# A change to a kernel

A Trainium2 kernel in raw Bass. Each change is traced through the code before it is run; then its result is given, and at the end why.

## The inputs

From the reference program:

~~~python
D_MODEL = 1024
BATCH = 1
SEQ = 256
DEPTH = 2
DEC_BATCH = 8
DEC_SEQ = 4
PAST_LEN = 2048
PAGE_SIZE = 128
N_BRANCH = 4
BRANCH_WIDTH = D_MODEL // N_BRANCH
EPS = 1e-6
GLA_HEADS = 4
GLA_HEAD_K = BRANCH_WIDTH // GLA_HEADS // 2
GLA_HEAD_V = BRANCH_WIDTH // GLA_HEADS
GLA_GATE_RANK = 16
GLA_GATE_TAU = 16.0
GLA_CHUNK = 32
MLA_HEADS = 4
MLA_NOPE_DIM = 64
MLA_ROPE_DIM = 32
MLA_V_DIM = BRANCH_WIDTH // MLA_HEADS
MLA_Q_LORA = 256
MLA_KV_LORA = 128
ROPE_THETA = 10000.0
Q_BLOCK = 128
RWKV_HEADS = 4
RWKV_HEAD = BRANCH_WIDTH // RWKV_HEADS
RWKV_DECAY_LORA = 64
RWKV_A_LORA = 64
RWKV_GATE_LORA = 128
RWKV_LN_EPS = 64e-5
MLSTM_HEADS = 4
MLSTM_HEAD_QK = BRANCH_WIDTH // MLSTM_HEADS
MLSTM_HEAD_V = BRANCH_WIDTH // MLSTM_HEADS
MLSTM_CHUNK = 64
MEM_LEN = 256
CA_HEADS = 4
CA_HEAD_DIM = D_MODEL // CA_HEADS
D_FF = 2816
CONV_W = 3
GLA_SIZES = (GLA_HEADS * GLA_HEAD_K, GLA_HEADS * GLA_HEAD_K, GLA_HEADS * GLA_HEAD_V, GLA_GATE_RANK, GLA_HEADS * GLA_HEAD_V)
~~~

The reference program's inputs, by name, type and shape:

~~~text
x_prompt: float32 [1, 256, 1024]
x_sample: float32 [8, 4, 1024]
mem_prompt: float32 [1, 256, 1024]
cache_ckv: float32 [2, 160, 128, 128]
cache_kpe: float32 [2, 160, 128, 32]
page_table: int32 [8, 16]
cache_mem_k: float32 [2, 8, 256, 4, 256]
cache_mem_v: float32 [2, 8, 256, 4, 256]
state_gla: float32 [2, 8, 4, 32, 64]
state_rwkv: float32 [2, 8, 4, 64, 64]
state_rwkv_shift: float32 [2, 8, 1024]
state_mlstm_c: float32 [2, 8, 4, 64, 64]
state_mlstm_n: float32 [2, 8, 4, 64]
state_mlstm_m: float32 [2, 8, 4]
state_conv: float32 [2, 8, 2, 2816]
norm_pre_mix: float32 [2, 1024]
norm_post_mix: float32 [2, 1024]
norm_pre_ca: float32 [2, 1024]
norm_post_ca: float32 [2, 1024]
norm_pre_ffn: float32 [2, 1024]
norm_post_ffn: float32 [2, 1024]
w_in: float32 [2, 1024, 7352]
gla_w_gate2: float32 [2, 16, 128]
gla_b_gate: float32 [2, 128]
gla_norm: float32 [2, 64]
mla_norm_q: float32 [2, 256]
mla_norm_kv: float32 [2, 128]
mla_w_uq: float32 [2, 256, 384]
mla_w_uk: float32 [2, 4, 128, 64]
mla_w_uv: float32 [2, 4, 128, 64]
rwkv_mu: float32 [2, 1024]
rwkv_w0: float32 [2, 256]
rwkv_w2: float32 [2, 64, 256]
rwkv_a0: float32 [2, 256]
rwkv_a2: float32 [2, 64, 256]
rwkv_g2: float32 [2, 128, 256]
rwkv_k_k: float32 [2, 256]
rwkv_k_a: float32 [2, 256]
rwkv_r_k: float32 [2, 4, 64]
rwkv_ln_w: float32 [2, 256]
rwkv_ln_b: float32 [2, 256]
mlstm_i_bias: float32 [2, 4]
mlstm_f_bias: float32 [2, 4]
mlstm_norm: float32 [2, 256]
w_branch: float32 [2, 4, 256, 1024]
w_out: float32 [2, 1024, 1024]
ca_norm_mem: float32 [2, 1024]
ca_w_q: float32 [2, 1024, 1024]
ca_w_k: float32 [2, 1024, 1024]
ca_w_v: float32 [2, 1024, 1024]
ca_w_o: float32 [2, 1024, 1024]
ffn_w_up: float32 [2, 1024, 5632]
ffn_conv_w: float32 [2, 3, 2816]
ffn_conv_b: float32 [2, 2816]
ffn_w_down: float32 [2, 2816, 1024]
~~~

## The kernel

This version passes the check below. Parts that the changes do not touch are left out, as marked.

~~~python
from contextlib import ExitStack
import numpy as np
import concourse.bass as bass
from concourse import mybir
F32 = mybir.dt.float32
I32 = mybir.dt.int32
ALU = mybir.AluOpType
ACT = mybir.ActivationFunctionType
AX = mybir.AxisListType
P = 128
D = 1024
KD = D // P
L = 2
TP, NB, TS = 256, 8, 4
NS = NB * TS
N = TP + NS
PAGES, PAGE = 16, 128
KV_SLOTS = 4
# ... lines 19 to 22 left out
MEM = 256
CH = 64
NCH = TP // CH
TT = [(0, 128), (128, 128), (256, NS)]
EXT = 1 + TP + NB * (1 + TS)
EXC = 2 + TP + NB * (2 + TS)
NEG = -1e30
DECAY = float(np.exp(-0.5))
SCALE_MLA = 96.0 ** -0.5
SCALE_CA = 256.0 ** -0.5
# ... lines 33 to 46 left out
    _v += _n
NMAT = _v
# ... lines 49 to 55 stand in the diff
NCON = _v
SLOT = 16
RING = 5
GEMM_BANKS = 4
def plan():
    tiles, at = [], 0
    def add(stage, index, n, reader, hold=False):
        nonlocal at
        tiles.append((stage, index, at, n, reader))
        if not hold:
            at += n
# ... lines 67 to 77 left out
    for half in range(2):
# ... lines 79 to 99 left out
STAGES = {
# ... lines 101 to 105 left out
                     "post_ffn_done"),
    "gla_tensor": ("gla_z", "gla_turned", "gla_att", "gla_ds", "gla_o", "gla_ss"),
# ... lines 108 to 114 stand in the diff
    "mlstm_scalar": ("ml_log", "ml_exp", "ml_sq", "ml_r"),
    "mlstm_vector": ("ml_abs", "ml_rows", "ml_gw", "ml_k", "ml_h", "ml_c", "ml_state", "ml_done"),
# ... lines 117 to 122 left out
def program(nc, t_in, t_out):
    with ExitStack() as ctx:
# ... lines 125 to 127 left out
        def S(name):
            name = SERIES.get(name, name)
            if name not in sems:
                sems[name] = ctx.enter_context(nc.semaphore(name))
            return sems[name]
        def at(name, n=1):
            return S(name), n + PLACE.get(name, 0)
# ... lines 135 to 139 left out
        X = sb("x_residual", [P, KD, N])
        H = sb("h_normed", [P, KD, N])
        O = sb("o_branches", [P, KD, N])
        SQ = sb("squares", [P, KD, N])
# ... lines 144 to 150 left out
        ps = ctx.enter_context(nc.psum_tensor("banks", [P, 8, 512], F32))
        def carve(word, *shape):
            n = int(np.prod(shape))
            assert word + n <= WORK, (word, n)
            a = work[:, word:word + n]
            if len(shape) == 2:
                a = a.rearrange("p (a b) -> p a b", a=shape[0])
            elif len(shape) == 3:
                a = a.rearrange("p (a b c) -> p a b c", a=shape[0], b=shape[1])
            return a, word + n
        def C(name, n=None, rows=P, r0=0):
            n = {"ident": P, "ones": P}.get(name, 1) if n is None else n
            return con[r0:r0 + rows, CON[name]:CON[name] + n]
# ... lines 164 to 167 left out
        ident = C("ident")
        eps, eps_r, one = C("eps"), C("eps_r"), C("one")
        kv, kr, w0 = [], [], 0
# ... lines 171 to 176 left out
        g_t1, w0 = carve(g0, N)
        g_t2, w0 = carve(w0, N)
        g_t3, w0 = carve(w0, N)
        g_cum, w0 = carve(w0, N)
        g_eb, w0 = carve(w0, N)
        g_enb, w0 = carve(w0, N)
        g_ebe, w0 = carve(w0, N)
        g_q, w0 = carve(w0, N)
        g_k, w0 = carve(w0, N)
        g_ke, w0 = carve(w0, N)
        g_ktok, w0 = carve(w0, 3, P)
        g_att, w0 = carve(w0, 3, 512)
        sqf = SQ[:, :, :].rearrange("p a b -> p (a b)")
        g_vb = sqf[:, 0:4 * NB * 64].rearrange("p (h n) -> p h n", h=4)
        g_st, w0 = carve(w0, NCH + 1, 64)
        g_ra, w0 = carve(w0, 2, N)
        g_s0, w0 = carve(w0, NB, 64)
        g_s1, _ = carve(g0, NB, 64)
        m_cqn, w0 = carve(g0, 2, N)
        m_qn, w0 = carve(w0, 2, N)
        m_rr, w0 = carve(w0, 2, N)
        m_ta, w0 = carve(w0, N)
        m_tb, w0 = carve(w0, N)
        m_kt, _ = carve(g0, 4, 512)
        m_ck, w0 = carve(w0, N)
        m_cktok, w0 = carve(w0, 3, P)
# ... lines 203 to 223 stand in the diff
        l_ie, w0 = carve(w0, EXT)
        l_me, w0 = carve(w0, EXT)
        l_b, w0 = carve(w0, N)
        l_nm, w0 = carve(w0, N)
        l_g, w0 = carve(w0, N)
        L_WE, L_EM, L_WI, L_SO = 0, N, 2 * N, 2 * N + NS
        l_rows, w0 = carve(w0, 2 * N + NS + NB)
        l_mo, w0 = carve(w0, 1 + NB)
        l_m0, w0 = carve(w0, NB)
        l_gw, w0 = carve(w0, 24)
        l_kw, w0 = carve(w0, 3, 256)
        l_w, w0 = carve(w0, 4, 416)
        l_vb, w0 = carve(w0, 4, NB * 64)
        l_c0, w0 = carve(w0, 2, NB * 64)
        l_n0, w0 = carve(w0, 2, NB)
        l_nbc, w0 = carve(w0, 2, NB, 64)
        l_so, w0 = carve(w0, 2, NB)
        l_qw, w0 = carve(w0, 2, NS)
        l_den, w0 = carve(w0, 2, N)
        l_h, w0 = carve(w0, 2, N)
        l_r, w0 = carve(w0, 2, N)
        l_cp, w0 = carve(w0, 2, 64)
        l_np, w0 = carve(w0, 2)
        r_tw, w0 = carve(0, N)
        r_sg, w0 = carve(w0, N)
        r_s, w0 = carve(w0, 2, N)
        r_a, w0 = carve(w0, 2, N)
        r_g, w0 = carve(w0, 2, N)
        r_kk, w0 = carve(w0, 2, N)
        r_t, w0 = carve(w0, 2, N)
        r_cs, w0 = carve(w0, 2, N)
        r_csx, w0 = carve(w0, 2, N)
        r_cse, w0 = carve(w0, 2, N)
        r_rk, w0 = carve(w0, 2, N)
        r_al, w0 = carve(w0, 2, N)
        r_be, w0 = carve(w0, 2, N)
        r_ka, w0 = carve(w0, 2, N)
        r_rh, w0 = carve(w0, 2, N)
        r_bo, w0 = carve(w0, 2, N)
        r_d = work[:, w0 - 5 * 2 * N:w0 - 5 * 2 * N + 8 * (EXT - 1)].rearrange("p (a b) -> p a b", a=8)
        r_tok, w0 = carve(w0, 4, 256)
        r_at, w0 = carve(w0, 4, P)
        r_tm, w0 = carve(w0, 4, P)
        r_tt, w0 = carve(w0, 4, P)
        r_x, w0 = carve(w0, 4, P)
        r_off, w0 = carve(w0, 4, P)
        r_bt, w0 = carve(w0, 4, P)
        r_rb, w0 = carve(w0, 4, P)
        r_rkm, w0 = carve(w0, 4, P)
        r_bv, w0 = carve(w0, 256)
        r_gt, w0 = carve(w0, 2, P)
        r_u, w0 = carve(w0, 256)
        r_st, w0 = carve(w0, 2, 64)
        r_s0, w0 = carve(w0, 2, NB * 64)
# ... lines 278 to 281 left out
        c_mem, w0 = carve(0, KD, MEM)
        c_mkt, w0 = carve(w0, KD, MEM)
        c_mv, w0 = carve(w0, 2, D)
        c_kv = []
# ... lines 286 to 299 stand in the diff
        f_s, w0 = carve(w0, KF, 2 * NB)
        f_o, w0 = carve(w0, KF, 2 * (1 + NB))
        def per_batch(ap, n):
            return ap.rearrange("p (b t) -> p b t", t=n)
        def smp(ap):
            return per_batch(ap[:, TP:N], TS)
# ... lines 306 to 326 left out
        def dma(eng, name, dst, src):
            dq[name] = dq.get(name, 0) + 16
            eng.dma_start(dst, src).then_inc(S(name), 16)
        with nc.Block() as block:
            @block.sync
            def _(sp):
                sp.dma_start(con[:, :], t_in["const"]).then_inc(S("load_once"), 16)
                sp.dma_start(X[:, :, :], t_in["x"]).then_inc(S("load_once"), 16)
                sp.dma_start(pages[:, :], t_in["pages"]).then_inc(S("load_once"), 16)
                sp.wait_ge(*at("load_once", 48))
        with nc.Fori(0, L) as layer:
# ... lines 338 to 347 left out
            with nc.Block() as block:
                @block.sync
                def _(sp):
                    def slot(s):
                        if s >= RING:
                            sp.wait_ge(*at("gemm_done", slot_done(s - RING)))
                        src = t_in["w"][bass.ds(layer, 1), s].rearrange("o p a -> (o p) a")
# ... lines 355 to 361 stand in the diff
                            full = S(f"kv_full{b % KV_SLOTS}")
                            src = t_in["pool_ckv"][bass.ds(layer, 1), bass.ds(page, 1)].rearrange("o g p a -> (o g p) a")
                            sp.dma_start(kv[b % KV_SLOTS][:, p, :], src).then_inc(full, 16)
                            src = t_in["pool_kpe"][bass.ds(layer, 1), bass.ds(page, 1)].rearrange("o g p a -> (o g p) a")
                            r = slice(32 * (p % 4), 32 * (p % 4) + 32)
                            sp.dma_start(kr[b % KV_SLOTS][r, p // 4, :], src).then_inc(full, 16)
# ... lines 368 to 379 left out
                def _(pool):
# ... lines 381 to 411 left out
                    for i in range(2 * NB):
                        if i >= 4:
                            pool.wait_ge(*at("ca_ss_s", i - 3) if i < 4 + NB else at("ca_o_s", i - 3 - NB))
                        src = t_in["mem_k" if i < NB else "mem_v"][bass.ds(layer, 1), i % NB].rearrange("o p a -> (o p) a")
                        dma(pool, f"ca_full{i % 4}", c_kv[i % 4][:, :], src)
                        if i == 3:
                            read_done(pool, "mem_v")
                            dma(pool, "stores_mem", dram_out("mem_kt"), c_mkt[:, :, :])
                            dma(pool, "stores_mem", dram_out("mem_v"), c_mv[:, :, :])
                    pool.wait_ge(*at("ca_oc", 3))
                    pool.wait_ge(*at("stores_mem", 32))
                    dma(pool, "load_conv", f_s[:, :, :], dram("conv"))
                    pool.wait_ge(*at("conv_state", KF))
                    dma(pool, "stores_conv", dram_out("conv_ps"), f_o[:, :, :])
                    pool.wait_ge(*at("stores_conv", 16))
                @block.tensor
                def _(pe):
                    mm = nc.tensor.matmul
                    def add(out, lhs, rhs):
                        return mm(out, lhs, rhs, start=False, stop=True, skip_group_check=True)
                    def put(out, lhs, rhs):
                        return mm(out, lhs, rhs, start=True, stop=True, skip_group_check=True)
                    def turn(out, in_):
                        k = in_.shape[0]
                        return nc.tensor.transpose(out, in_, ident[0:k, 0:k])
# ... lines 437 to 534 left out
                    put(ps[:, 3, 0:N], C("ones"), SQ[:, 4, :]).then_inc(S("mla_ss"), 1)
# ... lines 536 to 550 left out
                    for qt in range(2):
# ... lines 552 to 560 left out
                        for b in range(qt + 1):
                            for h in range(4):
                                last = turn(ps[:, 4 + b, h * P:(h + 1) * P], m_p[:, h, b * P:(b + 1) * P])
                        last.then_inc(S("mla_pt"), 1)
                        pe.wait_ge(*at("mla_ptc", qt + 1))
                        for h in range(4):
                            for b in range(qt + 1):
                                last = mm(ps[:, 6, h * P:(h + 1) * P], m_cktok[:, b, :], m_pt[:, b, h, :],
# ... lines 569 to 633 stand in the diff
                        last = put(ps[hb:hb + 64, h // 2, 0:N], M("uv", h * 64, (h + 1) * 64), m_ol[:, h, :])
# ... lines 635 to 637 left out
                    for i, (c0, n) in enumerate(TT):
# ... lines 639 to 831 left out
                    pe.wait_ge(*at("mixed", KD))
# ... lines 833 to 847 left out
                    for qt in range(2):
# ... lines 849 to 859 left out
                        for h in range(4):
                            for j in range(2):
                                d = 2 * h + j
                                for b in range(2):
                                    last = mm(ps[:, 6 + d // 4, d % 4 * P:(d % 4 + 1) * P], c_mv[:, b, d * P:(d + 1) * P],
# ... lines 865 to 896 stand in the diff
                    sum_squares("pre_ffn")
                    pe.wait_ge(*at("pre_ffn_done"))
                    for g, t in tiles_of("ffn_a", "ffn_g"):
                        gemm(g, lambda k: H[:, k, :])
# ... lines 901 to 905 left out
                def _(act):
                    step = Steps(act, "act_step")
                    A = nc.scalar.activation
                    def copy(out, in_, signal=None):
                        step(A(out, in_, ACT.Copy), signal)
                    def wait(name, n=1):
                        act.wait_ge(*at(name, n))
# ... lines 913 to 955 left out
                    for qt in range(2):
                        nk = (qt + 1) * P
                        wait("mla_max", qt + 1)
                        for h in range(4):
                            step(A(m_p[:, h, 0:nk], ps[:, h, 0:nk], ACT.Exp, bias=m_nm[:, h:h + 1], scale=SCALE_MLA,
                                   accum_out=m_sum[:, h:h + 1]), "mla_p" if h == 3 else None)
                        wait("mla_pt", qt + 1)
                        for b in range(qt + 1):
                            copy(m_pt[:, b, :, :], ps[:, 4 + b, :].rearrange("p (h t) -> p h t", h=4),
# ... lines 965 to 982 stand in the diff
                    step(A(l_t[0:4, :], l_t[0:4, :], ACT.Exp))
                    step(A(l_t[0:4, :], l_t[0:4, :], ACT.Ln, bias=one[0:4, :]), "ml_log")
                    wait("ml_rows")
                    step(A(l_rows[0:4, :], l_rows[0:4, :], ACT.Exp), "ml_exp")
# ... lines 987 to 1051 left out
                    wait("mixed", KD)
# ... lines 1053 to 1072 left out
                    for qt in range(2):
                        wait("ca_max", qt + 1)
                        for h in range(4):
                            step(A(c_p[:, h, :], ps[:, h, 0:MEM], ACT.Exp, bias=c_nm[:, h:h + 1], scale=SCALE_CA,
                                   accum_out=c_sum[:, h:h + 1]), "ca_p" if h == 3 else None)
                        wait("ca_pt", qt + 1)
                        copy(c_pt, ps[:, 4:6, :].rearrange("p b (h t) -> p b h t", h=4), "ca_ptc")
# ... lines 1080 to 1090 stand in the diff
                    wait("post_ca_done")
                    squares("pre_ffn", X[:, :, :])
# ... lines 1093 to 1111 left out
                def _(dve):
                    step = Steps(dve, "dve_step")
                    v = nc.vector
                    def wait(name, n=1):
                        dve.wait_ge(*at(name, n))
                    def tt(out, a, b, op, signal=None):
                        step(v.tensor_tensor(out, a, b, op), signal)
                    def ts(out, a, s1, s2, op0, op1=None, signal=None):
                        if op1 is None:
                            step(v.tensor_scalar(out, a, s1, None, op0), signal)
                        else:
                            step(v.tensor_scalar(out, a, s1, s2, op0, op1), signal)
                    def stt(out, a, s, b, op0, op1, signal=None):
                        step(v.scalar_tensor_tensor(out, a, s, b, op0, op1), signal)
                    def copy(out, in_, signal=None):
                        step(v.tensor_copy(out, in_), signal)
                    def fill(out, value, signal=None):
                        step(v.memset(out, value), signal)
                    MUL, ADD, SUB, MAX, MIN = ALU.mult, ALU.add, ALU.subtract, ALU.max, ALU.min
# ... lines 1131 to 1188 left out
                    for r in (32, 64, 96):
                        copy(m_kp[r:r + 32, :], m_kp[0:32, :], "mla_norm" if r == 96 else None)
                    wait("mla_q")
                    copy(m_qn, ps[:, 2:4, 0:N])
                    tt(m_ta, ps[:, 4, 0:N], C("cos", N), MUL)
                    tt(m_tb, ps[:, 5, 0:N], C("sin", N), MUL)
# ... lines 1195 to 1209 stand in the diff
                        step(v.tensor_reduce(m_mx[:, :], ps[:, 0:4, 0:nk], AX.X, MAX))
                        ts(m_nm, m_mx, -SCALE_MLA, None, MUL, signal="mla_max")
                        wait("mla_p", qt + 1)
                        step(v.reciprocal(m_rec, m_sum))
# ... lines 1214 to 1255 stand in the diff
                    stt(l_t[0:4, :], l_x[0:4, :], -1.0, l_x[0:4, :], MUL, MIN, "ml_abs")
                    fill(l_fe[0:4, :], NEG)
                    fill(l_ie[0:4, :], 0.0)
                    ts(ext_prompt(l_ie[0:4]), PR[0:4, MIX1, 0:TP], V("i_bias", 0, 4), None, ADD)
                    ts(ext_sample(l_ie[0:4]), smp(PR[0:4, MIX1, :]), V("i_bias", 0, 4), None, ADD)
# ... lines 1261 to 1422 left out
                    for g, t in tiles_of("up"):
# ... lines 1424 to 1428 left out
                        if n:
                            tt(PR[:, d, :], PR[:, d, :], RS[:, :], ADD, "mixed" if n == 3 else None)
                    normed("mem", c_mem, c_mem, MEM)
                    residual("post_mix")
                    normed("pre_ca", H, X)
# ... lines 1434 to 1457 stand in the diff
                    wait("ca_oc", 3)
                    for i in range(2):
                        fill(f_a[:, i, 0:2], 0.0, "conv_halo")
                    g_tiles = tiles_of("ffn_g")
                    for k in range(KF + 1):
# ... lines 1463 to 1474 left out
                        if k >= 1:
# ... lines 1476 to 1479 left out
                            c, src = f_c[:, j % 2, :], ps[:, g % GEMM_BANKS, :]
# ... lines 1481 to 1491 left out
        with nc.Block() as block:
            @block.sync
            def _(sp):
                sp.dma_start(t_out["y"], X[:, :, :]).then_inc(S("store_y"), 16)
                sp.wait_ge(S("store_y"), 16)
# ... lines 1497 to 1502 left out
def constants():
    c = np.zeros((P, NCON), np.float32)
    def put(name, a):
        c[:a.shape[0], CON[name]:CON[name] + a.shape[1]] = a
    i = np.arange(P)
    row, col = i[:, None], i[None, :]
# ... lines 1509 to 1517 left out
    for j in range(6):
# ... lines 1519 to 1521 left out
        if j == 0:
            put("level0", later.T * 1.0)
    put("bias_tok", np.where(col <= row, 0.0, NEG))
    m = np.zeros((P, 416))
# ... lines 1526 to 1535 stand in the diff
        c[h, at:at + 64] = 1
    put("batch", (np.arange(NS)[:, None] // TS == np.arange(NB)[None, :]) * 1.0)
    half = 16
    freq = (np.float32(10000.0) ** (-np.arange(half, dtype=np.float32) / np.float32(half))).astype(np.float32)
    pos = np.concatenate([np.arange(TP), PAGES * PAGE + np.arange(NS) % TS]).astype(np.float32)
    ang = (pos[None, :] * freq[:, None]).astype(np.float32).astype(np.float64)
    put("cos", np.tile(np.cos(ang), (8, 1)))
    put("sin", np.tile(np.concatenate([-np.sin(ang), np.sin(ang)]), (4, 1)))
# ... lines 1544 to 1550 left out
def col(a, n):
# ... lines 1552 to 1562 left out
    kr = w[:, o_mla + 384:o_mla + 416]
# ... lines 1564 to 1567 left out
    tok = np.concatenate([w[:, 256:512], w[:, o_ml + 512:o_ml + 768]], 1)
# ... lines 1569 to 1583 left out
def kernel(**inputs):
# ... lines 1585 to 1602 left out
    for name, src in (("w0", "rwkv_w0"), ("a0", "rwkv_a0"), ("k_k", "rwkv_k_k"), ("k_a", "rwkv_k_a"), ("ln_w", "rwkv_ln_w"),
                      ("ln_b", "rwkv_ln_b"), ("ml_norm", "mlstm_norm"), ("norm_q", "mla_norm_q")):
# ... lines 1605 to 1646 left out
    t_in = {k: nc.dram_tensor("in_" + k, t.shape, mybir.dt.from_np(t.dtype), kind="ExternalInput").ap()
# ... lines 1648 to 1653 left out
    tok = lambda t: t.transpose(0, 2, 1)
# ... lines 1655 to 1659 left out
    mm = tok(o["ml_m_ps"])
# ... lines 1661 to 1671 left out
~~~

## The check

Each version is built for the chip and then run in the instruction-level simulator with its race detector on. The run must end, and the outputs must be finite and agree with the reference within bounds. A version can fail by a data race, a semaphore race, a deadlock, NaN or inf, wrong values, a read of memory that it has not written, or a refusal by the build. The simulator fills memory that was never written with NaN and refuses most reads of bytes that still belong to an earlier tile.

## Change 1, to the kernel above

~~~diff
--- before.py
+++ after.py
@@ -49,7 +49,7 @@
 _v, CON = 0, {}
 for _name, _n in (("ident", 128), ("ones", 128), ("blk64", 128), ("upper", 128), ("strict", 128), ("upper_s", NS),
                   ("strict_s", NS), ("level", 6 * 128), ("level0", 128), ("bias_tok", 128), ("bias_m", 416),
-                  ("bias_own", NS), ("bias_own_t", 128), ("sel_h", 4 * 128), ("sel_p", 2 * 128), ("batch", NB), ("cos", N), ("sin", N),
+                  ("bias_own", 128), ("sum_own", 64), ("mem_own", NB), ("sel_h", 4 * 128), ("sel_p", 2 * 128), ("batch", NB), ("cos", N), ("sin", N),
                   ("reset", N), ("reset_m", N), ("eps", 1), ("eps_r", 1), ("one", 1), ("kk_b", 1)):
     CON[_name] = _v
     _v += _n
@@ -108,7 +108,7 @@
     "gla_scalar": ("gla_log", "gla_exp", "gla_sq", "gla_r"),
     "gla_vector": ("gla_abs", "gla_cum", "gla_k", "gla_kt", "gla_attm", "gla_state", "gla_done"),
     "mla_tensor": ("mla_ss", "mla_q", "mla_ql", "mla_own", "mla_o"),
-    "ca_vector": ("ca_sub_s", "ca_pn_s", "ca_pts"),
+    "ca_sample": ("ca_po", "ca_oc_s"),
     "mla_scalar": ("mla_sq", "mla_r", "mla_qlc", "mla_done"),
     "mla_vector": ("mla_norm", "mla_qn", "mla_qs", "mla_own_max"),
     "mlstm_tensor": ("ml_turned", "ml_num", "ml_mean", "ml_ds", "ml_ss"),
@@ -203,21 +203,27 @@
         m_kp, w0 = carve(w0, N)
         m_qp, w0 = carve(w0, N)
         m_ql, w0 = carve(w0, 4, N)
-        m_qls, w0 = carve(w0, P)
-        m_qps, w0 = carve(w0, P)
+        m_qz, w0 = carve(w0, 64 * NB + 48)
+        m_qpz, w0 = carve(w0, 64 * NB)
         m_ol, w0 = carve(w0, 4, N)
         m_mx, w0 = carve(w0, 4)
         m_nm, w0 = carve(w0, 4)
         m_sum, w0 = carve(w0, 4)
         m_rec, w0 = carve(w0, 4)
+        m_top, w0 = carve(w0, NB // 2)
+        m_otop, w0 = carve(w0, NB // 2)
         m_p = sqf[:, 0:1024].rearrange("p (h s) -> p h s", h=4)
         m_pt = sqf[:, 1024:2048].rearrange("p (b h t) -> p b h t", b=2, h=4)
-        m_ps = [sqf[:, i * 512:(i + 1) * 512].rearrange("p (b g c) -> p b g c", b=2, c=16) for i in range(2)]
-        m_po = sqf[0:NS, 1024:1024 + P]
-        m_cm = sqf[:, 1152:1152 + P]
-        m_dg = sqf[:, 1280:1280 + P]
-        m_rc = sqf[:, 1408:1408 + P]
-        m_m = sqf[:, 1536:1540]
+        m_ps = sqf[:, 0:512]
+        m_pts = sqf[:, 512:1024].rearrange("p (i r) -> p i r", i=4)
+        m_own = sqf[:, 1024:1024 + P]
+        m_po = sqf[:, 1152:1152 + NS]
+        m_pot = sqf[0:NS, 1280:1280 + P]
+        m_os = sqf[0:64, 1408:1408 + P]
+        m_row = sqf[0:1, 1536:1536 + P]
+        m_tops = sqf[0:1, 1664:1664 + NS]
+        m_sums = sqf[:, 1700:1702]
+        m_recs = sqf[0:64, 1702:1703]
         l_x, w0 = carve(0, N)
         l_t, w0 = carve(w0, N)
         l_fe, w0 = carve(w0, EXT)
@@ -286,14 +292,15 @@
         for i in range(4):
             a, w0 = carve(w0, 2 * D)
             c_kv.append(a)
-        c_pts, w0 = carve(w0, NB, 2, 16)
+        c_pts, w0 = carve(w0, NB, 2, P)
         c_mx, w0 = carve(w0, 8)
-        c_nm, w0 = carve(w0, 4)
+        c_nm, w0 = carve(w0, 8)
         c_sum, w0 = carve(w0, 8)
         c_rec, w0 = carve(w0, 8)
         c_p = sqf[:, 0:1024].rearrange("p (h s) -> p h s", h=4)
         c_pt = sqf[:, 1024:2048].rearrange("p (b h t) -> p b h t", b=2, h=4)
         c_ps = sqf[:, 0:NB * MEM].rearrange("p (b s) -> p b s", b=NB)
+        c_po = sqf[:, NB * MEM:NB * MEM + 256]
         f_f, w0 = carve(0, KF, N)
         f_a, w0 = carve(w0, 2, EXC)
         f_c, w0 = carve(w0, 2, EXC - 2)
@@ -355,7 +362,7 @@
                         sp.dma_start(ring[:, s % RING, :], src).then_inc(S(f"slot_full{s % RING}"), 16)
                     def cache(b):
                         if b >= KV_SLOTS:
-                            sp.wait_ge(*at("mla_pv", (b - KV_SLOTS) // 2 + 1))
+                            sp.wait_ge(*at("mla_pv", b - KV_SLOTS + 1))
                         for p in range(PAGES):
                             page = sp.value_load(pages[0:1, b * PAGES + p:b * PAGES + p + 1],
                                                  min_val=0, max_val=POOL - 1)
@@ -569,65 +576,76 @@
                                           start=b == 0, stop=b == qt)
                         last.then_inc(S("mla_ol"), 1)
                     pe.wait_ge(*at("mla_qs"))
-                    put(ps[:, 7, 0:NS], m_qls, m_ck[:, TP:N])
-                    add(ps[:, 7, 0:NS], m_qps[0:32, :], m_kp[0:32, TP:N])
-                    add(ps[:, 7, 0:NS], ident, C("bias_own", NS))
-                    put(ps[0:NS, 7, P:2 * P], m_ck[:, TP:N], m_qls)
-                    add(ps[0:NS, 7, P:2 * P], m_kp[0:32, TP:N], m_qps[0:32, :])
-                    add(ps[0:NS, 7, P:2 * P], ident[0:NS, 0:NS], C("bias_own_t", P, NS)).then_inc(S("mla_own"), 1)
-                    def page_turns(b, j):
+                    def q_rows(b, k):
+                        c = 64 * b + 48 - 16 * k
+                        return m_qz[:, c:c + 64]
+                    for b in range(NB):
+                        out = ps[64 * (b % 2):64 * (b % 2) + 64, 6, NS * (b // 2):NS * (b // 2) + NS]
+                        mm(out, q_rows(b, 0), m_ck[:, TP:N], start=b < 2, stop=False, skip_group_check=True)
+                        add(out, m_qpz[0:32, 64 * b:64 * b + 64], m_kp[0:32, TP:N])
+                    add(ps[:, 6, 0:P], ident, C("bias_own", P)).then_inc(S("mla_own"), 1)
+                    def turns(b, j):
                         n = 4 * b + j
                         if j == 0:
                             pe.wait_ge(*at(f"kv_full{b % KV_SLOTS}", 32 * PAGES * (b // KV_SLOTS + 1)))
                         if n >= 2:
                             pe.wait_ge(*at("pages_copied", n - 1))
                         for i in range(4):
-                            last = turn(ps[:, 4 + n % 2, i * P:(i + 1) * P], kv[b % KV_SLOTS][:, 4 * j + i, :])
+                            last = turn(ps[:, 4 + n % 2, i * P:(i + 1) * P], kv[b % KV_SLOTS][:, 4 * i + j, :])
                         last.then_inc(S("pages_turned"), 1)
-                    def page_scores(b, j):
-                        q = m_qls[:, 16 * b:16 * b + 16]
+                    def scores(b, j):
+                        out = ps[64 * (b % 2):64 * (b % 2) + 64, b // 2, :]
+                        if j == 0:
+                            mm(out, m_qpz[:, 64 * b:64 * b + 64], kr[b % KV_SLOTS].rearrange("p i s -> p (i s)"), start=True, stop=False)
                         pe.wait_ge(*at("pages_copied", 4 * b + j + 1))
-                        if b % 2 == 0 and b and j == 0:
-                            pe.wait_ge(*at("mla_taken", b // 2))
-                        for k in range(4):
-                            c = 64 * b + 16 * j
-                            last = mm(ps[:, k, c:c + 16], m_kt[:, j, k * P:(k + 1) * P], q, start=j == 0, stop=False,
-                                      skip_group_check=True)
+                        last = mm(out, q_rows(b, j), m_kt[:, j, :], start=False, stop=j == 3)
                         last.then_inc(S("page_scores"), 1)
-                        if j == 3:
-                            for k in range(4):
-                                r = slice(32 * k, 32 * k + 32)
-                                for i in range(4):
-                                    c = 64 * b + 16 * i
-                                    last = add(ps[:, k, c:c + 16], kr[b % KV_SLOTS][r, i, :], m_qps[r, 16 * b:16 * b + 16])
-                            last.then_inc(S("mla_ss_s"), 1)
+                    def maxima(g):
+                        pe.wait_ge(*at("mla_top", g + 1))
+                        turn(ps[0:1, 7, 0:P], m_top[:, g:g + 1]).then_inc(S("mla_topt"), 1)
+                    def maxima_back(g):
+                        pe.wait_ge(*at("mla_max_s", g + 1))
+                        turn(ps[:, 7, P:P + 1], m_row).then_inc(S("mla_maxt"), 1)
                     def attend(g):
                         pe.wait_ge(*at("mla_p_s", g + 1))
-                        pt, c = m_ps[g % 2], slice(32 * g, 32 * g + 32)
-                        for p in range(PAGES):
-                            mm(ps[:, 6, 256 + 32 * g:256 + 32 * g + 32], C("ones"), pt[:, :, p, :], start=p == 0, stop=False)
-                        mm(ps[:, 6, 256 + 32 * g:256 + 32 * g + 32], C("ones", P, NS), m_po[:, c], start=False, stop=True)
+                        for i in range(4):
+                            turn(ps[:, 6, i * P:(i + 1) * P], m_ps[:, i * P:(i + 1) * P])
+                        turn(ps[0:NS, 7, 2 * P:3 * P], m_po).then_inc(S("mla_pt_s"), 1)
+                        pe.wait_ge(*at("mla_pts", g + 1))
+                        put(ps[0:64, 7, 384:385], C("sum_own", 64), m_sums[:, 0:1])
+                        add(ps[0:64, 7, 384:385], C("sum_own", 64), m_sums[:, 1:2])
                         for b in (2 * g, 2 * g + 1):
-                            out = ps[:, 7, 256 + 16 * b:256 + 16 * b + 16]
+                            f = b % 2
+                            out = ps[32 * f:32 * f + 16, 7, P:2 * P]
                             for p in range(PAGES):
-                                mm(out, kv[b % KV_SLOTS][:, p, :], pt[:, b % 2, p, :], start=p == 0, stop=False)
-                            last = mm(out, m_cktok[0:NS, 2, :], m_po[:, 16 * b:16 * b + 16], start=False, stop=True)
-                        last.then_inc(S("mla_pv"), 1)
-                    for g in range(NB // 2):
-                        for b in (2 * g, 2 * g + 1):
-                            for j in range(4):
-                                page_turns(b, j)
-                                if j:
-                                    page_scores(b, j - 1)
-                            page_scores(b, 3)
-                        if g:
-                            attend(g - 1)
-                        pe.wait_ge(*at("mla_cmax", g + 1))
-                        turn(ps[:, 6, 0:P], m_cm).then_inc(S("mla_cmt"), 1)
-                        pe.wait_ge(*at("mla_diag", g + 1))
-                        r = slice(32 * g, 32 * g + 32)
-                        put(ps[:, 6, P:P + 32], C("ones", P, 32, 32 * g), m_dg[r, r]).then_inc(S("mla_mbc"), 1)
-                    attend(NB // 2 - 1)
+                                r = 64 * f + 16 * (p % 4)
+                                mm(out, m_pts[:, p // 4, r:r + 16], kv[b % KV_SLOTS][:, p, :], start=p == 0, stop=False)
+                            last = mm(out, m_pot[:, 64 * f:64 * f + 16], m_cktok[0:NS, 2, :], start=False, stop=True)
+                            last.then_inc(S("mla_pv"), 1)
+                    def outputs(g):
+                        pe.wait_ge(*at("mla_os", g + 1))
+                        turn(ps[:, 7, 0:64], m_os).then_inc(S("mla_ot"), 1)
+                    for b in range(NB):
+                        g = b // 2 - 1
+                        turns(b, 0)
+                        for j in range(4):
+                            if j < 3:
+                                turns(b, j + 1)
+                            scores(b, j)
+                            if b % 2 == 0 and g >= 0:
+                                if j == 0:
+                                    maxima(g)
+                                if j == 1:
+                                    maxima_back(g)
+                            elif b % 2 and g >= 0 and j == 0:
+                                outputs(g)
+                        if b % 2 == 0 and g >= 0:
+                            attend(g)
+                    g = NB // 2 - 1
+                    maxima(g)
+                    maxima_back(g)
+                    attend(g)
+                    outputs(g)
                     pe.wait_ge(*at("mla_ols", NB // 2))
                     for h in range(4):
                         hb = 64 * (h % 2)
@@ -865,32 +883,43 @@
                                               c_pt[:, b, h, :], start=b == 0, stop=b == 1)
                         last.then_inc(S("ca_o"), 1)
                     pe.wait_ge(*at("ca_oc", 2))
-                    for b in range(NB):
-                        pe.wait_ge(*at(f"ca_full{b % 4}", 16 * (b // 4 + 1)))
-                        k_t = c_kv[b % 4].rearrange("p (a s) -> p a s", a=KD)
-                        for h in range(4):
-                            for j in range(2):
-                                last = mm(ps[32 * h:32 * h + 32, b // 2, b % 2 * MEM:(b % 2 + 1) * MEM], O[:, 2 * h + j, TP:N],
-                                          k_t[:, 2 * h + j, :], start=j == 0, stop=j == 1)
-                        last.then_inc(S("ca_ss_s"), 1)
-                    pe.wait_ge(*at("ca_pn_s"))
-                    for b in range(NB):
-                        for s in range(2):
-                            c = b % 2 * 256 + s * P
-                            last = turn(ps[:, 4 + b // 2, c:c + P], c_ps[:, b, s * P:(s + 1) * P])
-                    last.then_inc(S("ca_pt_s"), 1)
-                    pe.wait_ge(*at("ca_pts"))
+                    def mem_scores(g):
+                        for b in (2 * g, 2 * g + 1):
+                            pe.wait_ge(*at(f"ca_full{b % 4}", 16 * (b // 4 + 1)))
+                            k_t = c_kv[b % 4].rearrange("p (a s) -> p a s", a=KD)
+                            for h in range(4):
+                                for j in range(2):
+                                    last = mm(ps[32 * h:32 * h + 32, g, b % 2 * MEM:(b % 2 + 1) * MEM], O[:, 2 * h + j, TP:N],
+                                              k_t[:, 2 * h + j, :], start=j == 0, stop=j == 1)
+                            last.then_inc(S("ca_ss_s"), 1)
+                    def mem_turns(g):
+                        pe.wait_ge(*at("ca_pn_s", g + 1))
+                        for b in (2 * g, 2 * g + 1):
+                            for s in range(2):
+                                c = b % 2 * 256 + s * P
+                                last = turn(ps[:, 4 + g, c:c + P], c_ps[:, b, s * P:(s + 1) * P])
+                        last.then_inc(S("ca_pt_s"), 1)
+                    for g in range(NB // 2):
+                        mem_scores(g)
+                        if g:
+                            mem_turns(g - 1)
+                    mem_turns(NB // 2 - 1)
                     for b in range(NB):
                         i = NB + b
+                        pe.wait_ge(*at("ca_pts", b // 2 + 1))
                         pe.wait_ge(*at(f"ca_full{i % 4}", 16 * (i // 4 + 1)))
                         v_b = c_kv[i % 4].rearrange("p (s d) -> p s d", s=2)
-                        for d in range(8):
-                            h, c = d // 2, (b * 8 + d) * TS
-                            for s in range(2):
-                                last = mm(ps[:, 0, c:c + TS], v_b[:, s, d * P:(d + 1) * P], c_pts[:, b, s, h * TS:(h + 1) * TS],
-                                          start=s == 0, stop=s == 1)
+                        for s in range(2):
+                            for h in range(4):
+                                r = slice(32 * h, 32 * h + 32)
+                                last = mm(ps[r, 0, 0:256], c_pts[:, b, s, r], v_b[:, s, 256 * h:256 * h + 256],
+                                          start=b == 0 and s == 0, stop=b == NB - 1 and s == 1)
                         last.then_inc(S("ca_o_s"), 1)
-                    pe.wait_ge(*at("ca_oc", 3))
+                    pe.wait_ge(*at("ca_po"))
+                    for j in range(2):
+                        last = turn(ps[:, 1, j * P:(j + 1) * P], c_po[:, j * P:(j + 1) * P])
+                    last.then_inc(S("ca_ot"), 1)
+                    pe.wait_ge(*at("ca_oc_s"))
                     for g, t in tiles_of("ca_o"):
                         gemm(g, lambda k: H[:, k, :])
                     sum_squares("post_ca")
@@ -965,18 +994,21 @@
                                  "mla_ptc" if b == qt else None)
                         wait("mla_ol", qt + 1)
                         copy(m_ol[:, :, qt * P:(qt + 1) * P], ps[:, 6, :].rearrange("p (h t) -> p h t", h=4), "mla_olc")
-                    for g in range(NB // 2):
-                        for b in (2 * g, 2 * g + 1):
-                            for j in range(4):
-                                n = 4 * b + j
-                                wait("pages_turned", n + 1)
-                                if b:
-                                    wait("page_scores", n - 3)
-                                copy(m_kt[:, j, :], ps[:, 4 + n % 2, :], "pages_copied")
-                        wait("mla_sub", g + 1)
-                        step(A(m_ps[g % 2], m_ps[g % 2], ACT.Exp, scale=SCALE_MLA))
-                        c = slice(32 * g, 32 * g + 32)
-                        step(A(m_po[:, c], m_po[:, c], ACT.Exp, scale=SCALE_MLA), "mla_p_s")
+                    def exps(g):
+                        wait("mla_nm", g + 1)
+                        step(A(m_ps, ps[:, g, :], ACT.Exp, bias=m_top[:, g:g + 1], scale=SCALE_MLA, accum_out=m_sums[:, 0:1]))
+                        step(A(m_po, m_own[:, NS * g:NS * g + NS], ACT.Exp, bias=m_top[:, g:g + 1], scale=SCALE_MLA,
+                               accum_out=m_sums[:, 1:2]), "mla_p_s")
+                    for b in range(NB):
+                        for j in range(4):
+                            n = 4 * b + j
+                            wait("pages_turned", n + 1)
+                            if b:
+                                wait("page_scores", n - 3)
+                            copy(m_kt[:, j, :], ps[:, 4 + n % 2, :], "pages_copied")
+                        if b % 2 == 0 and b:
+                            exps(b // 2 - 1)
+                    exps(NB // 2 - 1)
                     wait("mla_o")
                     copy(O[:, 2:4, :], ps[:, 0:2, 0:N], "mla_done")
                     wait("ml_abs")
@@ -1080,11 +1112,16 @@
                         wait("ca_o", qt + 1)
                         copy(H[:, :, qt * P:(qt + 1) * P].rearrange("p (a d) t -> p a d t", a=2),
                              ps[:, 6:8, :].rearrange("p a (d t) -> p a d t", d=4), "ca_oc")
-                    wait("ca_sub_s")
-                    step(A(c_ps, c_ps, ACT.Exp, scale=SCALE_CA), "ca_p_s")
+                    for g in range(NB // 2):
+                        wait("ca_max_s", g + 1)
+                        for b in (2 * g, 2 * g + 1):
+                            step(A(c_ps[:, b, :], ps[:, g, b % 2 * MEM:(b % 2 + 1) * MEM], ACT.Exp, bias=c_nm[:, b:b + 1],
+                                   scale=SCALE_CA, accum_out=c_sum[:, b:b + 1]), "ca_p_s" if b % 2 else None)
                     wait("ca_o_s", NB)
-                    copy(H[:, :, TP:N].rearrange("p d (b t) -> p d b t", t=TS),
-                         ps[:, 0, 0:NB * 8 * TS].rearrange("p (b d t) -> p d b t", b=NB, d=8), "ca_oc")
+                    copy(c_po, ps[:, 0, 0:256], "ca_po")
+                    wait("ca_ot")
+                    copy(H[:, :, TP:N].rearrange("p (h j) t -> p j h t", j=2),
+                         ps[:, 1, 0:256].rearrange("p (j h t) -> p j h t", j=2, h=4), "ca_oc_s")
                     into("ca_o", O)
                     squares("post_ca", O[:, :, :])
                     rstd("post_ca")
@@ -1195,15 +1232,17 @@
                     tt(m_qp, m_ta, m_tb, ADD)
                     copy(m_cktok[:, 0:2, :], ps[:, 6, 0:2 * P].rearrange("p (a b) -> p a b", a=2))
                     copy(m_cktok[0:NS, 2, :], ps[0:NS, 6, 2 * P:3 * P], "mla_qn")
-                    def by_head(a):
-                        return a.rearrange("p (b h t) -> p b h t", b=NB, h=4)
+                    qpz = m_qpz.rearrange("p (b k q) -> p b k q", b=NB, k=4)
+                    fill(m_qz, 0.0)
+                    fill(m_qpz, 0.0)
                     for h in range(4):
-                        copy(by_head(m_qps)[0:32, :, h, :], smp(m_qp)[32 * h:32 * h + 32])
-                    for r in (32, 64, 96):
-                        copy(m_qps[r:r + 32], m_qps[0:32])
+                        copy(qpz[0:32, :, 0, TS * h:TS * h + TS], smp(m_qp)[32 * h:32 * h + 32])
+                    for k in range(1, 4):
+                        copy(qpz[32 * k:32 * k + 32, :, k, :], qpz[0:32, :, 0, :])
                     wait("mla_qlc")
                     for h in range(4):
-                        copy(by_head(m_qls)[:, :, h, :], smp(m_ql[:, h, :]), "mla_qs" if h == 3 else None)
+                        copy(m_qz[:, 0:64 * NB].rearrange("p (b z) -> p b z", b=NB)[:, :, 48 + TS * h:48 + TS * h + TS],
+                             smp(m_ql[:, h, :]), "mla_qs" if h == 3 else None)
                     for qt in range(2):
                         nk = (qt + 1) * P
                         wait("mla_s", qt + 1)
@@ -1214,42 +1253,34 @@
                         tt(m_p[:, :, 0:nk], m_p[:, :, 0:nk],
                            m_rec.rearrange("p (h o) -> p h o", o=1).broadcast_to([P, 4, nk]), MUL, "mla_pn")
                     wait("mla_own")
-                    fill(m_cm, 0.0)
-                    step(v.tensor_reduce(m_m[:, 0:1], ps[:, 7, 0:NS], AX.X, MAX), "mla_own_max")
-                    def scaled(g):
-                        wait("mla_pv", g + 1)
-                        c = slice(32 * g, 32 * g + 32)
-                        step(v.reciprocal(m_rc[:, c], ps[:, 6, 256 + 32 * g:256 + 32 * g + 32]))
-                        view = lambda x: x.rearrange("p (b h t) -> p h b t", b=2, h=4)
+                    copy(m_own, ps[:, 6, 0:P])
+                    step(v.tensor_reduce(m_otop, ps[:, 6, 0:P].rearrange("p (g k) -> p g k", k=NS), AX.X, MAX), "mla_own_max")
+                    fill(m_os, 0.0)
+                    for g in range(NB // 2):
+                        wait("page_scores", 8 * g + 8)
+                        step(v.tensor_reduce(m_top[:, g:g + 1], ps[:, g, :], AX.X, MAX))
+                        tt(m_top[:, g:g + 1], m_top[:, g:g + 1], m_otop[:, g:g + 1], MAX, "mla_top")
+                        wait("mla_topt", g + 1)
+                        step(v.tensor_reduce(m_tops.rearrange("p (f q) -> p f q", f=2),
+                                             ps[0:1, 7, 0:P].rearrange("p (f k q) -> p f q k", f=2, k=4), AX.X, MAX))
+                        copy(m_row.rearrange("p (f k q) -> p f k q", f=2, k=4),
+                             m_tops.rearrange("p (f o q) -> p f o q", f=2, o=1).broadcast_to([1, 2, 4, 16]), "mla_max_s")
+                        wait("mla_maxt", g + 1)
+                        ts(m_top[:, g:g + 1], ps[:, 7, P:P + 1], -SCALE_MLA, None, MUL, signal="mla_nm")
+                        wait("mla_pt_s", g + 1)
+                        if g:
+                            wait("mla_pv", 2 * g)
+                        copy(m_pot, ps[0:NS, 7, 2 * P:3 * P])
+                        copy(m_pts, ps[:, 6, :].rearrange("p (i r) -> p i r", i=4), "mla_pts")
+                        wait("mla_pv", 2 * g + 2)
+                        step(v.reciprocal(m_recs, ps[0:64, 7, 384:385]))
+                        ts(m_os[0:16], ps[0:16, 7, P:2 * P], m_recs[0:16], None, MUL)
+                        ts(m_os[32:48], ps[32:48, 7, P:2 * P], m_recs[32:48], None, MUL, signal="mla_os")
+                        wait("mla_ot", g + 1)
                         j = TP + 2 * TS * g
-                        tt(m_ol[:, :, j:j + 2 * TS].rearrange("p h (b t) -> p h b t", b=2),
-                           view(ps[:, 7, 256 + 32 * g:256 + 32 * g + 32]), view(m_rc[:, c]), MUL, "mla_ols")
-                    for g in range(NB // 2):
-                        c, r = slice(32 * g, 32 * g + 32), slice(32 * g, 32 * g + 32)
-                        wait("mla_ss_s", 2 * g + 2)
-                        if g >= 2:
-                            wait("mla_pv", g - 1)
-                        for b in range(2):
-                            pt = m_ps[g % 2][:, b, :, :]
-                            c0 = 128 * g + 64 * b
-                            copy(pt.rearrange("p (j k) c -> p k j c", k=4),
-                                 ps[:, 0:4, c0:c0 + 64].rearrange("p k (j c) -> p k j c", c=16), "mla_taken" if b else None)
-                        if g:
-                            scaled(g - 1)
-                        step(v.tensor_reduce(m_cm[:, c].rearrange("p (b c) -> p b c", b=2), m_ps[g % 2].rearrange("p b g c -> p b c g"), AX.X, MAX),
-                             "mla_cmax")
-                        wait("mla_cmt", g + 1)
-                        step(v.tensor_reduce(m_m[r, 1:2], ps[r, 6, 0:P], AX.X, MAX))
-                        tt(m_m[r, 2:3], m_m[r, 1:2], m_m[r, 0:1], MAX)
-                        ts(m_dg[r, r], ident[r, r], m_m[r, 2:3], None, MUL, signal="mla_diag")
-                        wait("mla_mbc", g + 1)
-                        copy(m_rc[:, c], ps[:, 6, P:P + 32])
-                        for b in range(2):
-                            c0 = 32 * g + 16 * b
-                            pt, bc16 = m_ps[g % 2][:, b, :, :], m_rc[:, c0:c0 + 16].rearrange("p (o c) -> p o c", o=1)
-                            tt(pt, pt, bc16.broadcast_to([P, PAGES, 16]), SUB)
-                        tt(m_po[:, c], ps[0:NS, 7, P + 32 * g:P + 32 * g + 32], m_rc[0:NS, c], SUB, "mla_sub")
-                    scaled(NB // 2 - 1)
+                        copy(m_ol[:, :, j:j + 2 * TS].rearrange("p h (f t) -> p h f t", f=2),
+                             ps[:, 7, 0:64].rearrange("p (f r) -> p f r", f=2)[:, :, 0:16].rearrange("p f (h t) -> p h f t", h=4),
+                             "mla_ols")
                     wait("mla_done")
                     wait("load_ml", 48)
                     ts(l_x[0:4, :], PR[0:4, MIX2, :], V("f_bias", 0, 4), None, ADD)
@@ -1434,24 +1465,22 @@
                     for qt in range(2):
                         wait("ca_s", qt + 1)
                         step(v.tensor_reduce(c_mx[:, 0:4], ps[:, 0:4, 0:MEM], AX.X, MAX))
-                        ts(c_nm, c_mx[:, 0:4], -SCALE_CA, None, MUL, signal="ca_max")
+                        ts(c_nm[:, 0:4], c_mx[:, 0:4], -SCALE_CA, None, MUL, signal="ca_max")
                         wait("ca_p", qt + 1)
                         step(v.reciprocal(c_rec[:, 0:4], c_sum[:, 0:4]))
                         tt(c_p, c_p, c_rec[:, 0:4].rearrange("p (h o) -> p h o", o=1).broadcast_to([P, 4, MEM]), MUL, "ca_pn")
-                    wait("ca_ss_s", NB)
-                    wait("ca_oc", 2)
-                    sc = ps[:, 0:4, :].rearrange("p k (b s) -> p (k b) s", b=2)
-                    step(v.tensor_reduce(c_mx[:, :], sc, AX.X, MAX))
-                    tt(c_ps, sc, c_mx.rearrange("p (b o) -> p b o", o=1).broadcast_to([P, NB, MEM]), SUB, "ca_sub_s")
-                    wait("ca_p_s")
-                    step(v.tensor_reduce(c_sum[:, :], c_ps, AX.X, ADD))
-                    step(v.reciprocal(c_rec, c_sum))
-                    tt(c_ps, c_ps, c_rec.rearrange("p (b o) -> p b o", o=1).broadcast_to([P, NB, MEM]), MUL, "ca_pn_s")
-                    wait("ca_pt_s")
-                    for b in range(NB):
-                        src = ps[:, 4 + b // 2, b % 2 * 256:(b % 2 + 1) * 256].rearrange("p (s h k) -> p s h k", s=2, h=4)
-                        copy(c_pts[:, b].rearrange("p s (h t) -> p s h t", h=4), src[:, :, :, b * TS:(b + 1) * TS],
-                             "ca_pts" if b == NB - 1 else None)
+                    for g in range(NB // 2):
+                        b2 = slice(2 * g, 2 * g + 2)
+                        wait("ca_ss_s", 2 * g + 2)
+                        step(v.tensor_reduce(c_mx[:, b2], ps[:, g, :].rearrange("p (b s) -> p b s", b=2), AX.X, MAX))
+                        ts(c_nm[:, b2], c_mx[:, b2], -SCALE_CA, None, MUL, signal="ca_max_s")
+                        wait("ca_p_s", g + 1)
+                        step(v.reciprocal(c_rec[:, b2], c_sum[:, b2]))
+                        tt(c_rec[:, b2], c_rec[:, b2], C("mem_own", NB)[:, b2], MUL)
+                        tt(c_ps[:, b2, :], c_ps[:, b2, :], c_rec[:, b2].rearrange("p (b o) -> p b o", o=1).broadcast_to([P, 2, MEM]),
+                           MUL, "ca_pn_s")
+                        wait("ca_pt_s", g + 1)
+                        copy(c_pts[:, b2, :, :], ps[:, 4 + g, :].rearrange("p (b s r) -> p b s r", b=2, s=2), "ca_pts")
                     residual("post_ca")
                     normed("pre_ffn", H, X)
                     wait("load_conv", 16)
@@ -1526,10 +1555,12 @@
     m[:, 0:128] = m[:, 256:384] = np.where(row <= col, 0.0, NEG)
     m[:NS, 384:416] = np.where(same4 & (r4 <= c4), 0.0, NEG)
     put("bias_m", m)
-    k = np.arange(NS)[None, :]
-    own = np.where((k // TS == row // 16) & (k % TS <= row % TS), 0.0, NEG)
-    put("bias_own", own)
-    put("bias_own_t", own.T)
+    half, part, tok = row // 64, row // 16 % 4, row % TS
+    group, key = np.arange(P)[None, :] // NS, np.arange(P)[None, :] % NS
+    put("bias_own", np.where((part == 0) & (key // TS == 2 * group + half) & (key % TS <= tok), 0.0, NEG))
+    col = np.arange(64)[None, :]
+    put("sum_own", ((half == col // 32) & (row % 16 == col % 16)) * 1.0)
+    put("mem_own", (row % NS // TS == np.arange(NB)[None, :]) * 1.0)
     for h in range(4):
         c[h, CON["sel_h"] + h * P:CON["sel_h"] + (h + 1) * P] = 1
         at = CON["sel_p"] + h // 2 * P + h % 2 * 64
~~~

### Trace

**Step 1. The diff in order.**
- Constants: `bias_own` becomes 128 wide; `sum_own` and `mem_own` are added; `bias_own_t` goes.
- Stage table: `ca_vector` goes; `ca_sample` = `ca_po`, `ca_oc_s`.
- Carves: `m_qz`, `m_qpz`, `m_top`, `m_otop`, views of `sqf`; wider `c_pts` and `c_nm`; `c_po`.
- SP: `cache(b)` waits `mla_pv` at b-3.
- PE, MLA sample: own scores go to bank 6, page scores to banks 0-3, turns to 4-5, maxima, sums and outputs to 7.
- PE, CA sample: per-pair scores and turns, output in bank 0, turn into bank 1.
- ACT: `exps(g)`; CA exps per pair; `c_po` copy; last copy signals `ca_oc_s`.
- DVE: padded queries, per-pair maxima, reciprocals, `mla_ols`; CA per pair.
- `constants()`: new masks.

**Step 2. Padded queries.** `q_rows(b, k)` starts at column 64b+48-16k. The queries of b sit at 64b+48, so they appear at row 16k of the window. For b=0, k=0 the window is 48..112; for b=3, k=2 it is 208..272, queries at 240; for b=7, k=0 it is 496..560, and the carve is 64·8+48 = 560. The neighbours' queries, at 64b-16 and 64b+112, fall outside every window. `fill(m_qz, 0.0)` writes the rest before `mla_qs`. Never-written bytes are not read here.

**Step 3. Page mapping.** `turns(b, j)` takes `kv[..][:, 4 * i + j, :]`, so row part j, column block i is page 4i+j. SP puts rope page p at partitions 32(p%4), slot p//4, and `qpz[32k.., :, k, :]` places the query in part k, which agrees. `attend` reads `m_pts[:, p // 4, 64f + 16(p % 4)]`, the same page. Values agree.

**Step 4. Own scores and bank 6.** Question: is bank 6 free when the new writes begin? PE's lines run:
- `mm(ps[:, 6, h * P:(h + 1) * P], m_cktok[:, b, :], m_pt[:, b, h, :], ...)`, then `last.then_inc(S("mla_ol"), 1)`;
- `pe.wait_ge(*at("mla_qs"))`;
- `mm(out, q_rows(b, 0), m_ck[:, TP:N], start=b < 2, ...)` with `out` in `ps[..., 6, ...]`.

These lines end the qt loop and follow it, with no line left out between them.

The reader is ACT: `wait("mla_ol", qt + 1)`, then `copy(m_ol[:, :, qt * P:(qt + 1) * P], ps[:, 6, :]..., "mla_olc")`. For qt=0, PE must pass qt=1's left-out waits before reusing the bank. For qt=1, ACT starts only after `mla_ol` reaches 2, and PE goes on at once unless `mla_qs` holds it.

DVE raises `mla_qs` at `"mla_qs" if h == 3 else None`, before its own `for qt in range(2)`. PE's qt=1 work depends on DVE's `mla_max` and `mla_pn`, which come after it in DVE's order. So `mla_qs` is already met when PE arrives and orders nothing against `mla_olc`. No wait on the second `mla_olc` can lie earlier either: it needs the second `mla_ol`, which PE raises on the last matmul of that loop.

The old code wrote its own scores into bank 7, and reached bank 6 only after page copies that ACT issues after this copy. The new first write, b=0, goes to partitions 0-63, columns 0-31 of bank 6, inside the bytes ACT is reading. Finding: a TensorE write and a ScalarE read of the same bank and bytes are unordered. The Trainium skill's PSUM page says such a pair in one bank and quadrant is not arbitrated and collides.

**Step 5. Bank 7.** `maxima` writes 0:128; DVE reduces it and raises `mla_max_s`; `maxima_back` writes column 128; DVE reads it before `mla_nm`, and ACT's `mla_p_s` follows that. `attend` waits on `mla_p_s`, then `mla_pts`, and DVE reads the sums after `mla_pv` at 2g+2. `outputs` waits `mla_os`. Next round's `maxima(g+1)` waits on `mla_top`, which DVE raises after reading for `mla_ols`. Every handover has a wait.

**Step 6. Accumulation in bank 7.** The sum at column 384 uses `put` then `add`, and ends before the page outputs. The start for f=0 clears quadrant 0 and that for f=1 quadrant 1, bits only; the finished sum keeps its data. In bank 6, b=0 and b=1 clear both halves, and later columns have clear bits and are overwritten. Sound.

**Step 7. Can the page pipeline stall?** At b=2, PE issues `maxima(0)` after j=0 and `maxima_back(0)` after j=1, then j=2, 3 and `attend(0)`. DVE needs `page_scores` 8, met after b=1. ACT makes b=2's four page copies, then runs `exps(0)`, needing `mla_nm` 1, which follows `maxima_back(0)`. SP's b=4 needs `mla_pv` 1, from `attend(0)`; b=7 needs 4, from `attend(1)` at b=4. The tail runs group 3 alone. No cycle.

**Step 8. CA sample softmax.** Group g uses bank g for scores and 4+g for turns. ACT reads bank g after `ca_max_s`, which follows DVE's reduce. Output in bank 0 starts after `ca_pts` 1, by which time bank 0's readers are done. `c_po` takes 2048..2304 of `sqf`, which holds 8·288 = 2304 words. `mem_own` zeroes the rows of other batches, so summing over b gives each row its own batch. This closes.

**Step 9. The renamed signal.** ACT's sample copy now ends with `"ca_oc_s"`, where it ended with `"ca_oc"`. Increments of `ca_oc` per layer are now the two of ACT's qt loop. PE's wait was changed, but GpSimd still has `pool.wait_ge(*at("ca_oc", 3))` and DVE still has `wait("ca_oc", 3)` before `conv_halo`; neither is in a hunk. `ca_sample` gives `ca_oc_s` a different series, so it does not feed `ca_oc`. Part of the stage table is left out, but a name that counts to three fits poorly in a series whose members are placed one after another. On the printed lines the third increment never comes: a second fault, a hang late in layer 0.

**Step 10. Removed waits.** `mla_taken`, `mla_cmax`, `mla_diag` and `mla_sub` go with both ends. `ca_sub_s` goes with its wait. Nothing else is left over.

**Step 11. Weighing.** Two faults stand. The bank 6 race comes in the MLA stage of layer 0, long before the CA stage, and no semaphore path orders it on any schedule: PE issues the write right after the matmul that releases ACT's 512-column read. The missing third `ca_oc` would hang the run later, if it got that far. A run with the race detector on should stop at bank 6 first. The forecast is a data race, with the hang as the alternative if that overlap were not reported.

Verdict before the run: it fails with a data race (chance of passing: 3 in 100).

### Result

The version failed with a data race.

~~~text
PsumBankConflict: PSUM bank conflict (core 0): Activation READ(banks) and the earlier PE WRITE(banks) both use PSUM bank 6, partitions 0-31, and nothing orders them: the earlier instruction is PE instruction #385 and engine Activation is only synchronized with PE instructions through #376.
Prior Instruction I-4167 :  PE Matmult out=[dt.float32@banks_set+3136:[[4096, 64], [1, 32]]] in=[dt.float32@work_set+12800:[[17500, 128], [1, 32]], dt.float32@work_set+15248:[[17500, 128], [1, 64]]] start_tensor_calc=False stop_tensor_calc=False tile_size=(128, 64) tile_position=(0, 0) 
Current Instruction I-7136 : ACT Activation wait:S[mla_ol]>=2 out=[dt.float32@work_set+16144:[[17500, 128], [288, 4], [1, 128]]] in=[dt.float32@banks_set+3072:[[4096, 128], [1, 512]], 0, 1, 0] func=ActivationFunctionType.Copy  update:S[mla_olc]++1
~~~

## Trying a fix

Step 4 found this race: PE #385 is the b=0 `mm(out, q_rows(b, 0), ...)` into bank 6, and ACT's read waiting `mla_ol>=2` is the copy that raises `mla_olc`. PE needs `mla_olc` 2 first. Step 9's two stale `ca_oc` 3 waits need `ca_oc_s`.

~~~diff
--- before.py
+++ after.py
@@ -426,5 +426,5 @@
                             dma(pool, "stores_mem", dram_out("mem_kt"), c_mkt[:, :, :])
                             dma(pool, "stores_mem", dram_out("mem_v"), c_mv[:, :, :])
-                    pool.wait_ge(*at("ca_oc", 3))
+                    pool.wait_ge(*at("ca_oc_s"))
                     pool.wait_ge(*at("stores_mem", 32))
                     dma(pool, "load_conv", f_s[:, :, :], dram("conv"))
@@ -577,4 +577,5 @@
                         last.then_inc(S("mla_ol"), 1)
                     pe.wait_ge(*at("mla_qs"))
+                    pe.wait_ge(*at("mla_olc", 2))
                     def q_rows(b, k):
                         c = 64 * b + 48 - 16 * k
@@ -1485,5 +1486,5 @@
                     normed("pre_ffn", H, X)
                     wait("load_conv", 16)
-                    wait("ca_oc", 3)
+                    wait("ca_oc_s")
                     for i in range(2):
                         fill(f_a[:, i, 0:2], 0.0, "conv_halo")
~~~

ACT raises `mla_olc` once per query tile, so count 2 means that its last read of bank 6 is complete; ACT needs nothing later from PE to get there, so no cycle arises. GpSimd and DVE now wait for the last sample copy, which raises `ca_oc_s` once after `ca_po`. The remaining risk is a left-out wait on `ca_oc` 3, or a fault in the larger carves or later stages that the first stop hid. A pass is likelier than not. Chance of passing: 77 in 100.

The patched version passed the check.

With both mends in place the bank 6 conflict is gone and the run ends; the patched version was not run on a chip. The `ca_oc_s` hunks were not tested alone. The first try's "PE #385 is the b=0" write is false: 3136 - 3072 = 64, so it is b = 4. The wait cures the race but gives up overlapping the own scores with ACT's copy. Writing them to bank 7 again, with DVE's two reads moved, is another possible place.

## Why change 1 failed

The deciding rule is on the Trainium skill's PSUM page: two engines on one bank and quadrant need ordering. By that page a chip does not arbitrate; an overlap raises an error and spoils reads, and here the bytes being read are overwritten as well. Before the change the own scores went to another bank, and PE's next bank 6 write came after ACT's later page copies. The chip was not run.

The trace in hindsight. The forecast of a data race was right, and step 4 decided it. Its claim that `mla_qs` is already met holds on printed lines: PE waits for `mla_ptc` 2, ACT raises that after `mla_max` 2, and DVE raises `mla_max` after `mla_qs`.

Step 9's second fault, a third `ca_oc` that never comes, was never shown by a run, since the race stopped the failing version first. The patched version changes both stale waits, so its pass agrees with step 9 but does not prove it. That no left-out line waits for the third count is borne out by the run ending.

Step 10's list of removed waits is incomplete: `mla_ss_s`, `mla_cmt` and `mla_mbc` also go with both ends, and DVE's `wait("ca_oc", 2)` is dropped while its signal stays. None of these bears on the race.

To carry over. When a change moves a result into another PSUM bank, find the last access by each other engine to the same bank and quadrant, read or write, and check that a wait, or a chain of waits, puts its completion before the new write. A wait on a signal that was raised before that access does not order it.
